# A change to a kernel

A Trainium2 kernel in Tile. Each change is traced through the code before it is run; then its result is given, and at the end why.

## The inputs

From the reference program:

~~~python
D_MODEL = 1024
BATCH = 1
SEQ = 1024
DEPTH = 1
HEAD_DIM = 64
N_ATTN_HEADS = 8
N_KV_GROUPS = 2
HEADS_PER_GROUP = N_ATTN_HEADS // N_KV_GROUPS
ATTN_WIDTH = N_ATTN_HEADS * HEAD_DIM
CONV_WIDTH = D_MODEL - ATTN_WIDTH
KV_WIDTH = N_KV_GROUPS * HEAD_DIM
N_BRANCH = 3
CMP_BLOCK = 32
CMP_STRIDE = 16
CMP_HIDDEN = 4 * HEAD_DIM
SEL_BLOCK = 64
SEL_TOPK = 16
WINDOW = 512
Q_BLOCK = 128
CONV_K = 3
D_FF = 4 * D_MODEL
IN_WIDTH = ATTN_WIDTH + 6 * KV_WIDTH + N_BRANCH * N_ATTN_HEADS + 3 * CONV_WIDTH
EPS = 1e-6
NEG = -1e30
FORCE_BONUS = 1e4
kernel_name = "nsa_shortconv_hymba_trunk"
_drawn_inputs = setup_inputs
def setup_inputs(seed: int = 0) -> dict:
    key = jax.random.key(seed)
    ks = jax.random.split(key, 16)
    f32 = jnp.float32
    def nrm(k, shape, scale):
        return jax.random.normal(k, shape, f32) * scale
    return {
        'x': nrm(ks[0], (BATCH, SEQ, D_MODEL), 1.0),
        'g_mix_norm': 1.0 + nrm(ks[1], (DEPTH, D_MODEL), 0.02),
        'w_in': nrm(ks[2], (DEPTH, D_MODEL, IN_WIDTH), D_MODEL ** -0.5),
        'g_q': 1.0 + nrm(ks[3], (DEPTH, HEAD_DIM), 0.02),
        'g_k': 1.0 + nrm(ks[4], (DEPTH, N_BRANCH, HEAD_DIM), 0.02),
        'pe_cmp': nrm(ks[5], (DEPTH, 2, CMP_BLOCK, HEAD_DIM), 0.1),
        'w_cmp1': nrm(ks[6], (DEPTH, 2, CMP_BLOCK * HEAD_DIM, CMP_HIDDEN), (CMP_BLOCK * HEAD_DIM) ** -0.5),
        'b_cmp1': nrm(ks[7], (DEPTH, 2, CMP_HIDDEN), 0.01),
        'w_cmp2': nrm(ks[8], (DEPTH, 2, CMP_HIDDEN, HEAD_DIM), CMP_HIDDEN ** -0.5),
        'b_cmp2': nrm(ks[9], (DEPTH, 2, HEAD_DIM), 0.01),
        'conv_w': nrm(ks[10], (DEPTH, CONV_K, CONV_WIDTH), CONV_K ** -0.5),
        'g_out': 1.0 + nrm(ks[11], (DEPTH, D_MODEL), 0.02),
        'w_o': nrm(ks[12], (DEPTH, D_MODEL, D_MODEL), (2 * DEPTH * D_MODEL) ** -0.5),
        'g_ffn_norm': 1.0 + nrm(ks[13], (DEPTH, D_MODEL), 0.02),
        'w_up': nrm(ks[14], (DEPTH, D_MODEL, D_FF), D_MODEL ** -0.5),
        'w_down': nrm(ks[15], (DEPTH, D_FF, D_MODEL), (2 * DEPTH * D_FF) ** -0.5),
    }
def setup_inputs(seed=0):
    import zlib
    import numpy as np
    out = dict(_drawn_inputs(seed))
    spreads = {}
    factors = {'g_mix_norm': 2.831,
     'g_q': 8.0,
     'g_k': 8.0,
     'b_cmp1': 8.0,
     'b_cmp2': 8.0,
     'g_out': 4.544,
     'g_ffn_norm': 4.103}
    for name, (base, spread) in spreads.items():
        noise = np.random.default_rng([zlib.crc32(name.encode()), seed]).standard_normal(out[name].shape)
        drawn = base * np.exp(spread * noise) if base else spread * noise
        out[name] = __import__('jax').numpy.asarray(drawn.astype(out[name].dtype))
    for name, factor in factors.items():
        out[name] = (out[name] * factor).astype(out[name].dtype)
    return out
~~~

## The kernel

This version passes the check below. Parts that the changes do not touch are left out, as marked.

~~~python
import heapq
from contextlib import ExitStack
import numpy as np
import concourse.bass as bass
import concourse.tile as tile
from concourse import mybir
from concourse._compat import with_exitstack
F32 = mybir.dt.float32
F32R = mybir.dt.float32r
BF16 = mybir.dt.bfloat16
AF = mybir.ActivationFunctionType
ALU = mybir.AluOpType
AX = mybir.AxisListType
PSUM = bass.MemoryType.PSUM
DRAM = bass.MemoryType.DRAM
P = 128
T = 1024
D = 1024
NT = T // P
KD = D // P
H = 8
G = 2
R = H // G
HD = 64
AW = H * HD
CW = D - AW
# ... lines 27 to 32 left out
QUADS = ((0, 1, 2, 3), (4, 5, 6, 7))
# ... lines 34 to 39 left out
C_KV = AW
C_GATE = AW + 6 * G * HD
C_CONV = C_GATE + 3 * H
# ... lines 43 to 59 left out
    left, right = (side(s) for s in pattern.split("->"))
# ... lines 61 to 77 left out
    def rearrange(self, pattern, **sizes):
        split, order, merged = axes(pattern, self.shadow.shape, sizes)
        s = self.shadow.reshape(split).transpose(order).view()
        s.shape = merged
        return self.step(s, lambda a: a.rearrange(pattern, **sizes))
    def bitcast(self, dt):
        return self.step(self.shadow, lambda a: a.bitcast(dt))
    def unsqueeze(self, k):
        return self.step(np.expand_dims(self.shadow, k), lambda a: a.unsqueeze(k))
    def to_broadcast(self, shape):
        return self.step(np.broadcast_to(self.shadow, shape), lambda a: a.to_broadcast(shape))
# ... lines 89 to 114 left out
        self.base, self.bases, self.raw, self.port, self.plus = None, [], set(), False, 0.0
# ... lines 116 to 123 left out
class Plan:
# ... lines 125 to 144 left out
    def pool(self, **kw):
        outer = self
        class Pool:
            def __enter__(self):
                self.bases, self.real, self.bufs = [], None, kw.get("bufs", 1)
                self.name, self.dram = kw["name"], kw.get("space") == DRAM
                self.psum = kw.get("space") == PSUM
                self.node = outer.pool_node(self.enter)
                return self
            def enter(self):
                self.real_pool = outer.tc.tile_pool(**kw)
                self.real = self.real_pool.__enter__()
            def __exit__(self, *a):
                if outer.done:
                    self.real_pool.__exit__(None, None, None)
                else:
                    n = outer.pool_node(lambda: self.real_pool.__exit__(None, None, None))
                    for b in self.bases:
                        n.preds.update(x.k for x in b.nodes + [b.node])
                    self.bases = None
            def tile(self, shape, dtype, name, tag=None, bufs=None):
                k = dict(name=name)
                if tag is not None:
                    k["tag"] = tag
                if bufs is not None:
                    k["bufs"] = bufs
                b = Base(self, shape, dtype, k)
                ring = outer.rings.setdefault((id(self), tag or name), [bufs or self.bufs])
                b.ring, b.node = ring, outer.node(None, [self.node])
                b.node.base = b
                if len(ring) > 1:
                    b.node.preds.add(ring[-1].node.k)
                ring.append(b)
                outer.bases.append(b)
                self.bases.append(b)
                def make():
                    b.tile = self.real.tile(shape, dtype, **k)
                b.node.do.append(make)
                return View(b, b.shadow, ())
        return Pool()
# ... lines 185 to 190 left out
    def op(self, name, engine, method, a, kw):
        views = [("" if i else "out", v) for i, v in enumerate(a)] + list(kw.items())
        views = [(k, v) for k, v in views if isinstance(v, View)]
        preds, raw, touched = set(), set(), []
# ... lines 195 to 241 left out
    follow = ()
# ... lines 243 to 290 left out
    def schedule(self, weight=lambda n: -.03 * n.k, rings=True):
# ... lines 292 to 341 left out
        while True:
# ... lines 343 to 358 left out
            for e in names:
                if ready[e]:
                    t = free[e]
                elif wait[e]:
# ... lines 363 to 441 left out
def trunk_layer(ctx, tc, x, g_mix_norm, w_in, g_q, g_k, pe_cmp, w_cmp1, b_cmp1, w_cmp2, b_cmp2,
                conv_w, g_out, w_o, g_ffn_norm, w_up, w_down, out):
    plan = Plan(tc)
# ... lines 445 to 449 left out
    conv_w, w_o, w_up, w_down = conv_w[0], w_o[0], w_up[0], w_down[0]
    def pool(stack, name, bufs=1, side=None, space=None):
        kw = {}
        if side is not None:
            kw["side"] = side
        if space is not None:
            kw["space"] = space
        return stack.enter_context(plan.pool(name=name, bufs=bufs, reuse_waits="tile", **kw))
    def tt(eng, o, a, b, op):
        eng.tensor_tensor(o, a, b, op=op)
    def copy_act(o, i, scale=1.0):
        nc.scalar.activation(o, i, AF.Copy, scale=scale)
# ... lines 462 to 464 left out
    def mm3(ps, ah, al, bh, bl, first, last, **kw):
        nc.tensor.matmul(ps, ah, bh, start=first, stop=False, **kw)
        nc.tensor.matmul(ps, ah, bl, start=False, stop=False, **kw)
        nc.tensor.matmul(ps, al, bh, start=False, stop=last, **kw)
    def dup(ap):
        return ap.unsqueeze(1).to_broadcast([P, 2, HD])
    cst = pool(ctx, "cst")
    st = pool(ctx, "st", bufs=3)
    ident = cst.tile([P, P], F32, name="ident")
    nc.gpsimd.memset(ident, 0.0)
    nc.gpsimd.affine_select(out=ident, in_=ident, pattern=[[-1, P]], compare_op=ALU.not_equal, fill=1.0, base=0,
                            channel_multiplier=1)
    mhalf = cst.tile([P, H], F32, name="mhalf")
# ... lines 478 to 481 left out
    nc.scalar.activation(warm, ones, AF.Exp)
    cols = cst.tile([P, 68], F32, name="cols")
    gates = cst.tile([P, NT, G, 3, R], F32, name="gates")
    rconv = cst.tile([P, NT], F32, name="rconv")
    rffn = cst.tile([P, NT], F32, name="rffn")
    qscale = cst.tile([P, H], F32, name="qscale")
    for h in range(H):
        nc.gpsimd.memset(qscale[:, h:h + 1], 0.125 * 2.0 ** (h + 1))
    G_MIX, G_FFN, G_OUT, CONV0, PE0 = 0, 8, 16, 24, 36
    def rsqrt(o, ss, n, scale):
        t = st.tile([P, n], F32, name="rs_t", tag=f"rs{n}")
        nc.vector.tensor_scalar(t, ss, scale, EPS, op0=ALU.mult, op1=ALU.add)
        nc.gpsimd.tensor_tensor(o, t, mhalf[:, :n], op=ALU.pow)
    yacc = {}
    dram = pool(ctx, "dram", space=DRAM)
    kv_d = dram.tile([T, 2 * G * HD], F32, name="kv_d")
# ... lines 498 to 524 stand in the diff
        if alloc is None:
            raw = wp.tile(shape, F32, name="w_raw", bufs=2)
            hi, lo = wp.tile(shape, F32R, name="w_hi"), wp.tile(shape, F32R, name="w_lo")
        else:
            raw, hi, lo = alloc(shape)
        nc.sync.dma_start(raw, src)
        if gcol is None:
            copy_act(hi, raw)
            tt(lo_eng or nc.gpsimd, lo, raw, hi.bitcast(F32), ALU.subtract)
        else:
            for j in range(shape[1]):
                c = cols[:, gcol + j:gcol + j + 1]
                copy_act(hi[:, j], raw[:, j], scale=c)
                nc.vector.scalar_tensor_tensor(lo[:, j], raw[:, j], c, hi[:, j].bitcast(F32),
                                               op0=ALU.mult, op1=ALU.subtract)
        return hi, lo
    wiv = w_in.rearrange("(k p) n -> p k n", p=P)
    def w_chunk(c0, n, lo_eng=None):
        return [w_piece(wiv[:, 2 * j:2 * j + 2, c0:c0 + n], [P, 2, n], gcol=G_MIX + 2 * j)
                for j in range(4)]
    with ExitStack() as a:
        xp = pool(a, "xp", bufs=2, side="right")
        xts = [xp.tile([P, D], F32, name="xt", tag="xt", bufs=8) for _ in range(NT)]
        plan.plus = 100.0
        nc.sync.dma_start(xts[0], x2d[0:P])
        plan.plus = 50.0
# ... lines 551 to 556 left out
        plan.plus = 0.0
        tp = psB.tile([P, 512], F32, name="tp", tag="tr", bufs=3)
        nc.tensor.transpose(tp[:, :68], rows, ident[:68, :68])
        nc.vector.tensor_copy(cols, tp[:, :68])
        def norm_in(tb):
            xt = xts[tb]
            junk = xp.tile([P, D], BF16, name="junk", tag="junk", bufs=1)
            ss = st.tile([P, 1], F32, name="ss")
            nc.scalar.activation(junk, xt, AF.Square, accum_out=ss)
            ri = st.tile([P, 1], F32, name="ri")
            rsqrt(ri, ss, 1, 1.0 / D)
            nc.vector.tensor_scalar(xt, xt, ri, None, op0=ALU.mult)
            for half in range(2):
                tp = psB.tile([P, 4, P], F32, name="tp", tag="tr", bufs=3)
                for j in range(4):
                    k = half * 4 + j
                    nc.tensor.transpose(tp[:, j], xt[:, k * P:(k + 1) * P], ident)
                d = (slice(None), slice(half * 4, half * 4 + 4), slice((tb % 4) * P, (tb % 4 + 1) * P))
                split_psum(hTh[tb // 4][d], hTl[tb // 4][d], tp)
        nc.sync.dma_start(xts[1], x2d[P:2 * P])
        norm_in(0)
        kv_pieces = w_chunk(C_KV, 512)
        for tb in range(2, NT):
            last = nc.sync.dma_start(xts[tb], x2d[tb * P:(tb + 1) * P])
            if tb == 5:
                plan.follow = (last,)
# ... lines 583 to 588 stand in the diff
        pss = [psB.tile([P, 512], F32, name="zp", tag="mm") for _ in tbs]
        for j, (wh, wl) in enumerate(pieces):
            for ps, tb in zip(pss, tbs):
                t = slice((tb % 4) * P, (tb % 4 + 1) * P)
                for i in range(2):
                    k = 2 * j + i
                    mm3(ps[:, :n], hTh[tb // 4][:, k, t], hTl[tb // 4][:, k, t], wh[:, i], wl[:, i],
                        k == 0, k == KD - 1)
# ... lines 597 to 605 stand in the diff
            nc.vector.tensor_reduce(ss, sq.rearrange("p (g d) -> p g d", g=G), axis=AX.X, op=ALU.add)
            ri = st.tile([P, G], F32, name="kri")
            rsqrt(ri, ss, G, 1.0 / HD)
            for g in range(G):
# ... lines 610 to 630 stand in the diff
        plan.follow = ()
        def compress_steps():
            for kv in range(2):
                yield
                ch = cp.tile([P, 16, HD], F32, name="ch")
                for g in range(G):
                    c0 = kv * G * HD + g * HD
                    nc.sync.dma_start(ch[g * 64:(g + 1) * 64],
                                      kv_d[:, c0:c0 + HD].rearrange("(i p) d -> i p d", p=16))
                A = {}
                for half in range(2):
                    A[half] = (cp.tile([P, 8, P], F32R, name=f"ah{half}"), cp.tile([P, 8, P], F32R, name=f"al{half}"))
                for q4 in range(2):
                    yield
                    tp = psB.tile([P, 4, P], F32, name="tp", tag="tr", bufs=3)
                    for j in range(4):
# ... lines 647 to 653 stand in the diff
                        ah, al = A[half]
                        n = P - half
                        d = slice(q4 * 4, q4 * 4 + 4)
                        copy_act(ah[:, d, :n], raw[:, :, half:])
                        tt(nc.gpsimd, al[:, d, :n], raw[:, :, half:], ah[:, d, :n].bitcast(F32), ALU.subtract)
                for half in range(2):
                    if half:
                        for a_ in A[half]:
# ... lines 662 to 677 stand in the diff
                nc.scalar.activation(th, th, AF.Tanh, scale=GELU_C)
                nc.vector.tensor_scalar(hx, hx, 0.5, None, op0=ALU.mult)
                nc.vector.scalar_tensor_tensor(hx, th, 1.0, hx, op0=ALU.add, op1=ALU.mult)
                yield
# ... lines 682 to 699 stand in the diff
                    rsqrt(ri, ss, 1, 1.0 / HD)
                    nc.vector.scalar_tensor_tensor(kcn.rearrange("p (a d) -> p a d", a=2), dup(kc), ri,
                                                   dup(gk_bc[:, 0]), op0=ALU.mult, op1=ALU.mult)
                else:
                    for g in range(G):
                        cps = psB.tile([P, 512], F32, name="cps", tag="mm")
# ... lines 706 to 730 stand in the diff
            nc.scalar.activation(sq, z, AF.Square)
            ss = st.tile([P, H], F32, name="qss")
            nc.vector.tensor_reduce(ss, sq.rearrange("p (h d) -> p h d", h=H), axis=AX.X, op=ALU.add)
            ri = st.tile([P, H], F32, name="qri")
# ... lines 735 to 803 stand in the diff
        KH = [kp.tile([P, KW], F32R, name=f"KH{g}") for g in range(G)]
        KL = kp.tile([P, KW], F32R, name="KL")
        half = [slice(g * HD, (g + 1) * HD) for g in range(G)]
        def split_keys(g, c0, n, ps):
            copy_act(KH[g][:, c0:c0 + n], ps)
            tt(nc.vector, KL[half[g], c0:c0 + n], ps[half[g]], KH[g][half[g], c0:c0 + n].bitcast(F32), ALU.subtract)
        d_sw = kp.tile([P, 1152], F32, name="d_sw")
        d_c = kp.tile([P, 120], F32, name="d_c")
        d_edge = d_sw[:, 512:640]
        for d_, n, step, base in ((d_sw[:, 0:512], 512, 1, -896), (d_sw[:, 512:1152], 640, 1, -512), (d_c, 120, 16, -865)):
            nc.gpsimd.iota(d_, pattern=[[step, n]], base=base, channel_multiplier=-1,
                           allow_small_or_imprecise_dtypes=True)
            nc.gpsimd.affine_select(d_, d_, pattern=[[-step, n]], compare_op=ALU.is_ge, fill=-1e30,
                                    base=-base, channel_multiplier=1)
        nc.gpsimd.affine_select(d_edge, d_edge, pattern=[[1, P]], compare_op=ALU.is_gt, fill=-1e30,
                                base=0, channel_multiplier=-1)
# ... lines 820 to 826 stand in the diff
            split_keys(g, 0, NCMP, tpk[:, 0, g * 64:(g + 1) * 64])
        psB_stack.close()
        cps_stack, psP_stack = ctx.enter_context(ExitStack()), ctx.enter_context(ExitStack())
        psP = pool(psP_stack, "psP", bufs=3, space=PSUM, side="right")
        psC = pool(cps_stack, "psC", space=PSUM, side="right")
        psS_stack = ExitStack()
        psS = pool(psS_stack, "psS", bufs=2, space=PSUM)
        q_load = []
        def scores(tb, g, Qt, filler):
            Qg, Qz = Qt
            W = (tb + 1) * P
            WW = min(W, 640)
            nm = st.tile([P, 3, R], F32, name="nm")
            sm = st.tile([P, 3, R], F32, name="sm")
            pc = pts[g].tile([P, R, NCMP], F32, name="pc", bufs=1)
            Ps = []
            k_w = NCMP + T + W - WW
            N = NCMP + W
            cuts = [N] if N <= 512 else [320, N] if N <= 640 else [N - 512, N] if N <= 1024 else [320, N - 512, N]
            pieces = []
            c0 = 0
            for c1 in cuts:
                parts = [] if c0 else [(0, 0, NCMP, 0)]
                o = max(c0, NCMP)
                parts.append((1, o - NCMP, c1 - o, o - c0))
                pieces.append((c0, c1 - c0, parts))
                c0 = c1
            if WW == 640:
                pieces.append((k_w + 384, 256, [(2, 384, 256, 0)]))
# ... lines 856 to 871 left out
            for sl, r in enumerate(HEADS):
# ... lines 873 to 876 left out
                dst = {0: pc[:, r], 2: pt[:, 0:WW], 1: pt[:, 640:640 + W]}
                seen = set()
                for _, group in banks:
# ... lines 880 to 883 left out
                    for k, m, s0, parts in group:
                        for b, off, n, x in parts:
# ... lines 886 to 889 left out
                            nc.vector.tensor_tensor_reduce(out=dst[b][:, off:off + n], in0=s_[:, s0 + x:s0 + x + n],
                                                           in1=dd[:, d0 + off:d0 + off + n],
                                                           scale=sc, scalar=acc if b in seen else 1e20,
                                                           op0=ALU.add, op1=ALU.min, accum_out=acc)
                            seen.add(b)
                for b in (1, 2):
                    nc.scalar.activation(dst[b], dst[b], AF.Exp, bias=nm[:, b, sl:sl + 1],
                                         scale=-1.0, accum_out=sm[:, b, sl:sl + 1])
# ... lines 898 to 911 left out
            for sl, r in enumerate(HEADS):
                o = dst_w[sl]
                tt(nc.gpsimd, o, o, rr[:, 2, sl:sl + 1].to_broadcast([P, WW]), ALU.mult)
            c = rr[:, 0].rearrange(order, j=2).unsqueeze(3).to_broadcast([P, 2, 2, NCMP])
            tt(nc.gpsimd, pv, pv, c, ALU.mult)
            return (Ps, pc), ra
        def queries(tb):
            Qs = []
            for g in range(G):
                qx = kp.tile([P, R, 2, HD], F32, name="qx", bufs=1)
                q_load.append(nc.sync.dma_start(qx.rearrange("p h a d -> p (h a d)"),
                                                q_d[tb * P:(tb + 1) * P, g * 512:(g + 1) * 512]))
                tp = psP.tile([P, 4, P], F32, name="tpq", tag="pt")
                for r in range(R):
                    nc.tensor.transpose(tp[:, r], qx[:, r].rearrange("p a d -> p (a d)"), ident)
                Qg = kp.tile([P, R, P], F32R, name="Qg", bufs=3)
                Qz = kp.tile([P, R, P], F32R, name="Qz", bufs=2)
                copy_act(Qg, tp)
                nc.gpsimd.memset(Qz[half[1 - g]].bitcast(F32), 0.0)
                nc.gpsimd.tensor_copy(Qz[half[g]], Qg[half[g]])
                Qs.append((Qg, Qz))
            return Qs
        ssc = psS.tile([P, 512], F32, name="s_")[:, :NT]
        plan.plus = -10.0
        for tb in range(NT):
            nc.tensor.matmul(ssc[:, tb:tb + 1], sqs[tb // 4][:, (tb % 4) * P:(tb % 4 + 1) * P], ones,
                             start=True, stop=True)
        plan.plus = 0.0
        rsqrt(rconv, ssc, NT, 1.0 / CW)
# ... lines 941 to 948 stand in the diff
        for it, tb in [*enumerate(ORDER)][6:] + [*enumerate(ORDER)][:6]:
            xt = xq.tile([P, D], F32, name="xt") if it >= 6 else y_tile([P, D], f"y{tb}")
            nc.sync.dma_start(xt, x2d[tb * P:(tb + 1) * P])
            t = slice(tb * P, (tb + 1) * P)
            for nh in range(2):
                n = slice(nh * 512, (nh + 1) * 512)
                tag, bufs = (("ot", 2), ("ot", 2), ("ms", 1))[(it * 2 + nh) % 3]
# ... lines 956 to 962 stand in the diff
                yacc[tb] = xt
            else:
                nc.gpsimd.dma_start(x1_d[tb * P:(tb + 1) * P], xt)
            for i in range(2):
                if kts:
                    k_transposes(*kts.pop(0))
            if it == 3:
                Qn = queries(ORDER[0])
                first = scores(ORDER[0], 0, Qn[0], [])
    b_stack.close()
    e1 = pool(ctx, "e1", side="right")
    with ExitStack() as c_:
        wo_p = pool(c_, "wo_p", bufs=4, side="right")
        pp_ = pool(c_, "pp_", bufs=2, side="right")
        c2 = c_.enter_context(ExitStack())
        pq = pool(c2, "pq", bufs=2, side="right")
        pts.append(pool(c2, "pt1", side="right"))
        wo_pc = []
        VC.append(pq.tile([P, G, P], F32R, name="vco", bufs=1))
        nc.gpsimd.memset(VC[1][:64].bitcast(F32), 0.0)
        copy_act(VC[1][64:], VC[0][:64].bitcast(F32))
        def load_wo():
            for c in range(4):
                wo_pc.append(w_piece(wov[:, c:c + 1], [P, 1, D], gcol=G_OUT + c,
                                     alloc=lambda sh: (e1.tile(sh, F32, name="w_raw", tag="x"), wo_p.tile(sh, F32R, name="w_hi"), wo_p.tile(sh, F32R, name="w_lo"))))
        def weigh(tb, g, probs, rr, osb):
            Ps, pc = probs
            nw = min(tb + 1, 5)
            steps = []
            og = osb[:, g * 256:(g + 1) * 256].rearrange("p (i j d) -> p j i d", i=2, j=2)
            def load(ins):
                n = len(ins)
                tp = psP.tile([P, 4, P], F32, name="tp", tag="pt")[:, :n]
# ... lines 996 to 1023 left out
            def drain(n):
                while len(fifo) > n:
                    ot, first, last, hl, v = fifo.pop(0)
# ... lines 1027 to 1029 left out
            def block(ot, first, last, ins, v):
                hl = load(ins)
# ... lines 1032 to 1041 left out
            steps.append(lambda: drain(0))
# ... lines 1043 to 1045 left out
        def finish(tb, osb):
# ... lines 1047 to 1049 left out
            ri = st.tile([P, 1], F32, name="ri")
            rsqrt(ri, ss, 1, 1.0 / AW)
            tp = psC.tile([P, 4, P], F32, name="tpo", tag="ms", bufs=1)
# ... lines 1053 to 1057 left out
            for nh in range(2):
# ... lines 1059 to 1061 left out
                for c in range(4):
                    wh, wl = wo_pc[c]
# ... lines 1064 to 1082 left out
        for it, tb in enumerate(order):
# ... lines 1084 to 1117 left out
            hop[name] = [pl_.tile([P, 4, 512], F32R, name=f"{name}{q}") for q in "hl"]
        def turn(name, tb, row):
            tp = bank_e("tp").rearrange("p (a b) -> p a b", a=4)
# ... lines 1121 to 1141 left out
        def up_raw(q):
            raw = (ex.tile([P, KD, 2 * P], F32, name="wu", tag="x") if q % 3 == 0 else
                   vp.tile([P, KD, 2 * P], F32, name="wu", tag=("vs", "vw")[q % 3 - 1]))
# ... lines 1145 to 1150 left out
        def split(pair, raw, eng):
            hi, lo = pair
# ... lines 1153 to 1157 left out
        UP = {"A11": ("B11", "X"), "A12": ("B21", "W"), "S2": ("T2", "X"), "S1": ("T1", "Z"), "S3": ("T3", "X"),
# ... lines 1159 to 1161 left out
        def product(A, ps, name):
            wh, wl = [k4(a) for a in w_unit()]
            split((wh, wl), A[name], LO[name])
            b, chain = UP[name]
# ... lines 1166 to 1168 left out
            bh, bl = hop[b]
            for k in range(4):
                mm3(ps[chain], wh[:, k], wl[:, k], bh[:, k], bl[:, k], start and k == 0, k == 3,
                    skip_group_check=True)
# ... lines 1173 to 1187 left out
        for tb in late[:-1]:
            differences(tb)
        for tb in late[:-1]:
# ... lines 1191 to 1206 left out
        for tb in late[:-1]:
            turn("B22", tb, rows[tb][1])
            turn("T4", tb, rows[mate(tb)][1])
        tb = late[-1]
# ... lines 1211 to 1296 left out
    def down_raw(q):
        raw = (vp.tile([P, 2, D], F32, name="wd", tag=("vs", "vw")[q % 2]) if q % 4 < 2 else
# ... lines 1299 to 1320 left out
        X = [None] * 4
# ... lines 1322 to 1355 left out
def kernel(**inputs):
# ... lines 1357 to 1363 left out
    for name in _INS:
        a = _np.ascontiguousarray(inputs[name])
        arrays[f"in_{name}_dram"] = a
        args.append(nc.dram_tensor(f"in_{name}_dram", a.shape, _mybir.dt.from_np(a.dtype), kind="ExternalInput").ap())
    for i, (shape, dtype) in enumerate(_OUTS):
        dt = _mybir.dt.from_np(_np.dtype(dtype))
        args.append(nc.dram_tensor(f"out_{i}_dram", shape, dt, kind="ExternalOutput").ap())
# ... lines 1371 to 1375 left out
~~~

## The check

Each version is built for the chip and then run in the instruction-level simulator with its race detector on. The run must end, and the outputs must be finite and agree with the reference within bounds. A version can fail by a data race, a semaphore race, a deadlock, NaN or inf, wrong values, a read of memory that it has not written, or a refusal by the build. The simulator fills memory that was never written with NaN and refuses most reads of bytes that still belong to an earlier tile. Tile gives a tile its slot at its first write; tiles of one tag take their slots in the order in which the code first writes them, while other ready work may be reordered; a deadlock over slots is found when the kernel is built. The race detector takes semaphore waits and drains, with what follows from them, as order. Queue order serves between TensorE's matmuls and transposes, except in the row-tile case below; on another engine it does not order a compute instruction's write after an earlier compute instruction's read, whatever the distance. It also counts as data races, when nothing orders them, two engines on one PSUM bank and 32-partition quadrant, reads included; two matmuls from different row tiles of one tiling mode into one bank and quadrant; and two Pool instructions in which different Q7 cores both read or both write the same 16 partitions, the cores being counted from each operand's start partition. A wait on an engine's compute instruction covers its earlier compute instructions. Most reads of SBUF or PSUM bytes last written under another tensor's name are refused, padding included.

## Change 1, to the kernel above

~~~diff
--- before.py
+++ after.py
@@ -498,27 +498,23 @@
     q_d = dram.tile([T, 2 * AW], F32, name="q_d")
     x1_d = dram.tile([T, D], F32, name="x1_d")
     x2_d = dram.tile([T, D], F32, name="x2_d")
+    k_d = [dram.tile([T, G * 2 * HD], F32, name=f"k_d{br}") for br in range(2)]
+    v_d = {br: dram.tile([T, G * 2 * HD], F32, name=f"v_d{br}") for br in "sw"}
     u_d = [dram.tile([7, P, 512], F32, name=f"u_d{q}") for q in range(NPAIR)]
-    yp = pool(ctx, "yp")
-    vp = pool(ctx, "vp")
-    def y_tile(shape, name):
-        return yp.tile(shape, F32, name=name, tag="y", bufs=6)
-    V = {br: vp.tile([P, NT, G, 2, HD], F32R, name=f"v{br}", tag=f"v{br}") for br in ("s", "w")}
-    VC = [vp.tile([P, G, P], F32R, name="vc")]
+    lp = pool(ctx, "lp")
+    VC = [lp.tile([P, G, P], F32R, name="vc")]
     nc.gpsimd.memset(VC[0][64:].bitcast(F32), 0.0)
-    us = [y_tile([P, T + 2], f"u{i}") for i in range(2)]
-    kn = [y_tile([P, 2, 2, G, 2 * HD], f"kn{i}") for i in range(4)]
-    tl_stack = ExitStack()
-    tlp = pool(tl_stack, "tlp")
-    kcn = tlp.tile([P, 2 * HD], F32, name="kcn")
-    gq_bc = tlp.tile([P, HD], F32, name="gq_bc")
-    gk_bc = tlp.tile([P, 3, HD], F32, name="gk_bc")
     ht_stack = ExitStack()
     htp = pool(ht_stack, "htp")
     hTh = [htp.tile([P, KD, 512], F32R, name=f"hTh{i}") for i in range(2)]
     hTl = [htp.tile([P, KD, 512], F32R, name=f"hTl{i}") for i in range(2)]
-    b_stack = ExitStack()
-    wp = pool(b_stack, "wp", bufs=6, side="right")
+    b_stack, wp_stack = ExitStack(), ExitStack()
+    twp = pool(b_stack, "twp", side="right")
+    kcn = twp.tile([P, 2 * HD], F32, name="kcn")
+    gq_bc = twp.tile([P, HD], F32, name="gq_bc")
+    gk_bc = twp.tile([P, 3, HD], F32, name="gk_bc")
+    TD = {n: [twp.tile([P, 4, 512], F32R, name=f"{n}{q}") for q in "hl"] for n in ("t1", "t2")}
+    wp = pool(wp_stack, "wp", bufs=4, side="right")
     psB_stack = ExitStack()
     psB = pool(psB_stack, "psB", bufs=5, space=PSUM)
     def w_piece(src, shape, gcol=None, alloc=None, lo_eng=None):
@@ -583,6 +579,8 @@
                 nc.gpsimd.dma_start(gq_bc, g_q.partition_broadcast(P))
                 nc.gpsimd.dma_start(gk_bc, g_k.partition_broadcast(P))
                 plan.follow = ()
+                tt(nc.vector, gk_bc, gk_bc, gq_bc.unsqueeze(1).to_broadcast([P, 3, HD]), ALU.mult)
+                plan.follow = ()
         for tb in range(1, NT):
             norm_in(tb)
     def z_tokens(pieces, tbs, n, steps=iter(()), per=0):
@@ -597,9 +595,47 @@
             for _ in range(per):
                 next(steps, None)
         return list(zip(tbs, pss))
+    tdp = pool(ht_stack, "tdp")
+    TD["t4"] = [tdp.tile([P, 4, 512], F32R, name=f"t4{q}") for q in "hl"]
+    def quarter(i, j):
+        return [a[j][:, 4 * i:4 * i + 4] for a in (hTh, hTl)]
+    TD["b11"], TD["b12"], TD["b21"], TD["b22"] = quarter(0, 0), quarter(0, 1), quarter(1, 0), quarter(1, 1)
+    def split_sum(o, k, raw):
+        hi, lo = [a[:, k] for a in TD[o]]
+        copy_act(hi, raw)
+        tt(nc.vector, lo, raw, hi.bitcast(F32), ALU.subtract)
+    def token_sums(tp_):
+        f = {n: [a.bitcast(F32) for a in TD[n]] for n in TD}
+        for k in range(4):
+            (b11h, b11l), (b12h, b12l), (b21h, b21l), (b22h, b22l) = \
+                [[a[:, k] for a in f[n]] for n in ("b11", "b12", "b21", "b22")]
+            a, b = [tp_.tile([P, 512], F32, name=n, bufs=2) for n in ("ta", "tb")]
+            tt(nc.vector, a, b12h, b11h, ALU.subtract)
+            tt(nc.vector, b, b12l, b11l, ALU.subtract)
+            tt(nc.vector, a, a, b, ALU.add)
+            split_sum("t1", k, a)
+            tt(nc.vector, b, b22h, a, ALU.subtract)
+            tt(nc.vector, b, b, b22l, ALU.add)
+            split_sum("t2", k, b)
+            a = tp_.tile([P, 512], F32, name="ta", bufs=2)
+            tt(nc.vector, a, b21h, b, ALU.subtract)
+            tt(nc.vector, a, a, b21l, ALU.add)
+            split_sum("t4", k, a)
+    def third_sum(tp_):
+        f = {n: [a.bitcast(F32) for a in TD[n]] for n in ("b12", "b22")}
+        for k in range(4):
+            (ah, al), (bh, bl) = [[a[:, k] for a in f[n]] for n in ("b12", "b22")]
+            a, b = [tp_.tile([P, 512], F32, name=n, bufs=1) for n in ("ta", "tb")]
+            tt(nc.vector, a, bh, ah, ALU.subtract)
+            tt(nc.vector, b, bl, al, ALU.subtract)
+            tt(nc.vector, a, a, b, ALU.add)
+            split_sum("b12", k, a)
+    sums_stack = ExitStack()
+    token_sums(pool(sums_stack, "tsp"))
     with ExitStack() as b1:
         zt = pool(b1, "zt", bufs=2, side="right")
-        def k_norm(src, br, dst):
+        def k_norm(src, br, tb):
+            dst = zt.tile([P, G, 2 * HD], F32, name="krow")
             sq = zt.tile([P, G * HD], F32, name="ksq")
             nc.scalar.activation(sq, src, AF.Square)
             ss = st.tile([P, G], F32, name="kss")
@@ -610,21 +646,24 @@
                 nc.vector.scalar_tensor_tensor(dst[:, g].rearrange("p (a d) -> p a d", a=2),
                                                dup(src[:, g * HD:(g + 1) * HD]),
                                                ri[:, g:g + 1], dup(gk_bc[:, br]), op0=ALU.mult, op1=ALU.mult)
+            nc.sync.dma_start(k_d[br - 1][tb * P:(tb + 1) * P], dst.rearrange("p g d -> p (g d)"))
         def v_split(src, br, tb):
-            v = V[br][:, tb]
+            v = zt.tile([P, G, 2, HD], F32R, name="vrow")
             s = src.rearrange("p (g d) -> p g d", g=G)
             copy_act(v[:, :, 0], s)
             tt(nc.gpsimd, v[:, :, 1], s, v[:, :, 0].bitcast(F32), ALU.subtract)
+            nc.sync.dma_start(v_d[br][tb * P:(tb + 1) * P], v.rearrange("p g a d -> p (g a d)").bitcast(F32))
         for tb, ps in (a for tbs in ((0, 1), (2, 3), (4, 5, 6, 7)) for a in z_tokens(kv_pieces, tbs, 512)):
             z = zt.tile([P, 512], F32, name="z")
             copy_act(z, ps)
             nc.scalar.dma_start(kv_d[tb * P:(tb + 1) * P], z[:, 0:256])
-            k_norm(z[:, 256:384], 1, kn[tb // 2][:, tb % 2, 0])
+            k_norm(z[:, 256:384], 1, tb)
             v_split(z[:, 384:512], "s", tb)
+        sums_stack.close()
         cs = b1.enter_context(ExitStack())
         cp = pool(cs, "cp", side="right")
         b1_bc = cp.tile([P, 2, 256], F32, name="b1_bc")
-        b2_bc = tlp.tile([P, 2, HD], F32, name="b2_bc")
+        b2_bc = cp.tile([P, 2, HD], F32, name="b2_bc")
         plan.follow = (last,)
         nc.gpsimd.dma_start(b1_bc, b_cmp1.partition_broadcast(P))
         nc.gpsimd.dma_start(b2_bc, b_cmp2.partition_broadcast(P))
@@ -647,7 +686,7 @@
                         pp = q4 * 4 + j
                         nc.tensor.transpose(tp[:, j], ch[:, 2 * pp:2 * pp + 2], ident)
                     for half in range(2):
-                        raw = zt.tile([P, 4, P], F32, name="araw")
+                        raw = cp.tile([P, 4, P], F32, name="araw", bufs=1)
                         c0 = PE0 + kv * 16 + half * 8 + q4 * 4
                         pe = cols[:, c0:c0 + 4].unsqueeze(2).to_broadcast([P, 4, P])
                         tt(nc.vector, raw, tp, pe, ALU.add)
@@ -662,16 +701,18 @@
                             nc.gpsimd.memset(a_[:, :, P - 1:P].bitcast(F32), 0.0)
                 w1v = w_cmp1[kv].rearrange("(k p) n -> p k n", p=P)
                 hp = psB.tile([P, 512], F32, name="hp", tag="mm")
-                for j in range(4):
+                for j in range(8):
                     yield
-                    wh, wl = w_piece(w1v[:, 4 * j:4 * j + 4], [P, 4, 256], lo_eng=nc.vector)
-                    for i in range(4):
-                        k = 4 * j + i
+                    wh, wl = w_piece(w1v[:, 2 * j:2 * j + 2], [P, 2, 256], lo_eng=nc.vector,
+                                     alloc=lambda sh: [wp.tile(sh, F32, name="w_raw", bufs=2)] +
+                                     [cp.tile(sh, F32R, name="w1" + n, tag="w1", bufs=3) for n in "hl"])
+                    for i in range(2):
+                        k = 2 * j + i
                         ah, al = A[k // 8]
                         mm3(hp[:, :256], ah[:, k % 8], al[:, k % 8], wh[:, i], wl[:, i], k == 0, k == 15)
-                hx = tlp.tile([P, 256], F32, name="hx")
+                hx = cp.tile([P, 256], F32, name="hx")
                 tt(nc.vector, hx, hp[:, :256], b1_bc[:, kv], ALU.add)
-                th = tlp.tile([P, 256], F32, name="th", tag="th")
+                th = cp.tile([P, 256], F32, name="th", tag="th")
                 tt(nc.vector, th, hx, hx, ALU.mult)
                 nc.vector.tensor_scalar(th, th, 0.044715, 1.0, op0=ALU.mult, op1=ALU.add)
                 tt(nc.vector, th, th, hx, ALU.mult)
@@ -682,18 +723,18 @@
                 tp = psB.tile([P, 4, P], F32, name="tp", tag="tr", bufs=3)
                 for j in range(2):
                     nc.tensor.transpose(tp[:, j], hx[:, j * P:(j + 1) * P], ident)
-                hT = tlp.tile([P, 2, P], F32, name="hT", tag="th")
+                hT = cp.tile([P, 2, P], F32, name="hT", tag="th")
                 nc.vector.tensor_copy(hT, tp[:, 0:2])
-                w2 = tlp.tile([P, 2, HD], F32, name="w2")
+                w2 = cp.tile([P, 2, HD], F32, name="w2")
                 nc.sync.dma_start(w2, w_cmp2[kv].rearrange("(j p) d -> p j d", p=P))
                 yield
                 if kv == 0:
                     cps = psB.tile([P, 512], F32, name="cps", tag="mm")
                     for j in range(2):
                         nc.tensor.matmul(cps[:, :HD], hT[:, j], w2[:, j], start=j == 0, stop=j == 1)
-                    kc = tlp.tile([P, HD], F32, name="kc")
+                    kc = cp.tile([P, HD], F32, name="kc")
                     tt(nc.vector, kc, cps[:, :HD], b2_bc[:, 0], ALU.add)
-                    sq = tlp.tile([P, HD], F32, name="kcsq")
+                    sq = cp.tile([P, HD], F32, name="kcsq")
                     ss = st.tile([P, 1], F32, name="ss")
                     nc.scalar.activation(sq, kc, AF.Square, accum_out=ss)
                     ri = st.tile([P, 1], F32, name="ri")
@@ -706,25 +747,13 @@
                         for j in range(2):
                             nc.tensor.matmul(cps[:64, :HD], hT[:, j, g * 64:(g + 1) * 64], w2[:, j],
                                              start=j == 0, stop=j == 1)
-                        vc = tlp.tile([64, HD], F32, name="vcr")
+                        vc = cp.tile([64, HD], F32, name="vcr")
                         tt(nc.vector, vc, cps[:64, :HD], b2_bc[:64, 1], ALU.add)
                         copy_act(VC[0][:64, g, 0:HD], vc)
                         tt(nc.vector, VC[0][:64, g, HD:], vc, VC[0][:64, g, 0:HD].bitcast(F32), ALU.subtract)
         steps = compress_steps()
-        pieces = w_chunk(C_KV + 512, 280)
-        for tb, ps in (a for tbs in QUADS for a in z_tokens(pieces, tbs, 280, steps, 1)):
-            z = zt.tile([P, 512], F32, name="z")
-            copy_act(z[:, :280], ps[:, :280])
-            k_norm(z[:, 0:128], 2, kn[tb // 2][:, tb % 2, 1])
-            v_split(z[:, 128:256], "w", tb)
-            e = st.tile([P, 3 * H], F32, name="ge")
-            nc.scalar.activation(e, z[:, 256:280], AF.Exp, scale=-1.0)
-            for g in range(G):
-                eg = e[:, g * 12:(g + 1) * 12].rearrange("p (i j b) -> p b j i", i=2, b=3)
-                nc.vector.tensor_scalar(gates[:, tb, g].rearrange("p b (j i) -> p b j i", j=2), eg, 1.0, 1e20,
-                                        op0=ALU.add, op1=ALU.min)
         pieces = w_chunk(0, 512, lo_eng=nc.vector)
-        for tb, ps in (a for tbs in QUADS for a in z_tokens(pieces, tbs, 512, steps, 1)):
+        for tb, ps in (a for tbs in (QUADS[1], (0,), (1,), (2,), (3,)) for a in z_tokens(pieces, tbs, 512, steps, 1)):
             z = zt.tile([P, 512], F32, name="z")
             copy_act(z, ps)
             sq = zt.tile([P, 512], F32, name="qsq", bufs=1)
@@ -735,69 +764,182 @@
             rsqrt(ri, ss, H, 1.0 / HD)
             tt(nc.vector, ri, ri, qscale, ALU.mult)
             qn = zt.tile([P, H, 2, HD], F32R, name="qn", bufs=1)
-            for h in range(H):
-                c = slice(h * HD, (h + 1) * HD)
-                nc.vector.scalar_tensor_tensor(z[:, c], z[:, c], ri[:, h:h + 1], gq_bc, op0=ALU.mult, op1=ALU.mult)
+            zh = z.rearrange("p (h d) -> p h d", h=H)
+            tt(nc.vector, zh, zh, ri.unsqueeze(2).to_broadcast([P, H, HD]), ALU.mult)
             for g in range(G):
                 zg = z[:, g * 256:(g + 1) * 256].rearrange("p (r d) -> p r d", r=R)
                 qg = qn[:, g * R:(g + 1) * R]
                 copy_act(qg[:, :, g], zg)
-                tt(nc.gpsimd, qg[:, :, 1 - g], zg, qg[:, :, g].bitcast(F32), ALU.subtract)
+                tt(nc.vector, qg[:, :, 1 - g], zg, qg[:, :, g].bitcast(F32), ALU.subtract)
             nc.sync.dma_start(q_d[tb * P:(tb + 1) * P], qn.rearrange("p h a d -> p (h a d)").bitcast(F32))
         for _ in steps:
             pass
+        cs.close()
+        wc_stack = ExitStack()
+        wc = pool(wc_stack, "wc")
+        pieces = w_chunk(C_KV + 512, 280)
+        for tb, ps in (a for tbs in (QUADS[1], (0, 1), (2,), (3,)) for a in z_tokens(pieces, tbs, 280)):
+            z = zt.tile([P, 512], F32, name="z")
+            copy_act(z[:, :280], ps[:, :280])
+            k_norm(z[:, 0:128], 2, tb)
+            v_split(z[:, 128:256], "w", tb)
+            e = st.tile([P, 3 * H], F32, name="ge")
+            nc.scalar.activation(e, z[:, 256:280], AF.Exp, scale=-1.0)
+            for g in range(G):
+                eg = e[:, g * 12:(g + 1) * 12].rearrange("p (i j b) -> p b j i", i=2, b=3)
+                nc.vector.tensor_scalar(gates[:, tb, g].rearrange("p b (j i) -> p b j i", j=2), eg, 1.0, 1e20,
+                                        op0=ALU.add, op1=ALU.min)
+    wp_stack.close()
+    third_sum(wc)
     with ExitStack() as b2:
         mcp = pool(b2, "mcp", side="right")
         MCh = mcp.tile([P, 4, T], F32R, name="MCh")
         MCl = mcp.tile([P, 4, T], F32R, name="MCl")
         b2z = b2.enter_context(ExitStack())
-        cz = pool(b2z, "cz", bufs=2, side="right")
-        def z_chan(piece, th):
-            wh, wl = piece
-            ps = psB.tile([P, 512], F32, name="zc", tag="mm")
-            for k in range(KD):
-                mm3(ps, wh[:, k], wl[:, k], hTh[th][:, k], hTl[th][:, k], k == 0, k == KD - 1)
-            return ps
-        sqs = [cz.tile([P, 512], F32, name=f"sqs{th}", bufs=1) for th in range(2)]
-        for c in range(4):
-            def cpiece(which):
-                c0 = C_CONV + which * CW + c * P
-                return w_piece(wiv[:, :, c0:c0 + P], [P, KD, P], gcol=G_MIX)
-            u = us[c % 2]
+        cz = pool(b2z, "cz", side="right")
+        sqs = [cz.tile([P, 512], F32, name=f"sqs{th}") for th in range(2)]
+        def us_tile(name):
+            return cz.tile([P, T + 2], F32, name=name, tag="u", bufs=3)
+        def half_tile(name):
+            return cz.tile([P, 512], F32, name=name, tag="ct", bufs=3)
+        def channels(c0, c1):
+            A = {}
+            for j in range(2):
+                raw = wc.tile([P, 4, 2, P], F32, name="wcr", bufs=4)
+                ks = slice(4 * j, 4 * j + 4)
+                if c1 == c0 + P:
+                    nc.sync.dma_start(raw.rearrange("p k i n -> p k (i n)"), wiv[:, ks, c0:c0 + 2 * P])
+                else:
+                    for i, c in enumerate((c0, c1)):
+                        nc.sync.dma_start(raw[:, :, i], wiv[:, ks, c:c + P])
+                for k in range(4):
+                    copy_act(raw[:, k], raw[:, k], scale=cols[:, G_MIX + 4 * j + k:G_MIX + 4 * j + k + 1])
+                A[f"A1{j + 1}"], A[f"A2{j + 1}"] = raw[:, :, 0], raw[:, :, 1]
+            PART = {"A11": ("b11", "X"), "S1": ("t1", "Z"), "S2": ("t2", "X"), "A12": ("b21", "W"),
+                    "S3": ("b12", "X"), "S4": ("b22", "Z"), "A22": ("t4", "X")}
+            ps = {}
+            for name, (b, chain) in PART.items():
+                hi, lo = [wc.tile([P, 4, P], F32R, name=f"wcu{q}", bufs=3) for q in "hl"]
+                copy_act(hi, A[name])
+                tt(nc.vector, lo, A[name], hi.bitcast(F32), ALU.subtract)
+                if name == "A11":
+                    tt(nc.vector, A["A11"], A["A11"], A["A21"], ALU.subtract)
+                    tt(nc.vector, A["A21"], A["A21"], A["A22"], ALU.add)
+                    A["S3"], A["S1"] = A["A11"], A["A21"]
+                    A["S2"] = wc.tile([P, 4, P], F32, name="wcs", bufs=1)
+                    tt(nc.vector, A["S2"], A["A22"], A["S3"], ALU.subtract)
+                if name == "A12":
+                    tt(nc.vector, A["A12"], A["A12"], A["S2"], ALU.subtract)
+                    A["S4"] = A["A12"]
+                if chain not in ps:
+                    ps[chain] = psB.tile([P, 512], F32, name="z" + chain, tag="mm")
+                bh, bl = TD[b]
+                for k in range(4):
+                    mm3(ps[chain], hi[:, k], lo[:, k], bh[:, k], bl[:, k], k == 0 and name in ("A11", "A12", "S1"),
+                        k == 3, skip_group_check=True)
+                yield name, ps[chain]
+        def u_pair(c):
+            u = us_tile("u")
+            u0, u1 = u[:, 2:514], u[:, 514:1026]
             nc.vector.memset(u[:, 0:2], 0.0)
-            piece = cpiece(0)
-            for th in range(2):
-                ps = z_chan(piece, th)
-                copy_act(u[:, 2 + th * 512:2 + (th + 1) * 512], ps)
-            piece = cpiece(1)
-            for th in range(2):
-                ps = z_chan(piece, th)
-                a = u[:, 2 + th * 512:2 + (th + 1) * 512]
-                tt(nc.vector, a, ps, a, ALU.mult)
-            piece = cpiece(2)
-            next(steps, None)
+            for name, ps in channels(C_CONV + c * P, C_CONV + CW + c * P):
+                if name == "A11":
+                    copy_act(u0, ps)
+                elif name == "A12":
+                    tt(nc.vector, u0, ps, u0, ALU.add)
+                elif name == "S2":
+                    copy_act(u1, ps)
+                elif name == "S1":
+                    a = half_tile("ca")
+                    copy_act(a, ps)
+                elif name == "S3":
+                    tt(nc.vector, a, ps, a, ALU.add)
+                elif name == "S4":
+                    tt(nc.vector, u1, ps, u1, ALU.add)
+                    tt(nc.gpsimd, u1, u1, a, ALU.mult)
+                else:
+                    tt(nc.vector, u0, ps, u0, ALU.mult)
+            v = us_tile("cv")
             cw = [cols[:, CONV0 + j * 4 + c:CONV0 + j * 4 + c + 1] for j in range(3)]
             for th in range(2):
                 o = th * 512
-                v = cz.tile([P, 512], F32, name="cv", bufs=1)
-                nc.vector.tensor_scalar(v, u[:, o:o + 512], cw[0], None, op0=ALU.mult)
+                vh = v[:, o:o + 512]
+                nc.vector.tensor_scalar(vh, u[:, o:o + 512], cw[0], None, op0=ALU.mult)
                 for j in (1, 2):
-                    nc.vector.scalar_tensor_tensor(v, u[:, o + j:o + j + 512], cw[j], v,
-                                                   op0=ALU.mult, op1=ALU.add)
-                ps = z_chan(piece, th)
-                tt(nc.vector, v, ps, v, ALU.mult)
-                copy_act(MCh[:, c, o:o + 512], v)
-                tt(nc.gpsimd, MCl[:, c, o:o + 512], v, MCh[:, c, o:o + 512].bitcast(F32), ALU.subtract)
-                ceng = nc.vector if c == 3 else nc.gpsimd
-                if c == 0:
-                    tt(nc.gpsimd, sqs[th], v, v, ALU.mult)
+                    nc.vector.scalar_tensor_tensor(vh, u[:, o + j:o + j + 512], cw[j], vh, op0=ALU.mult, op1=ALU.add)
+            return v
+        def conv_out(c, th, vh):
+            t = slice(th * 512, (th + 1) * 512)
+            copy_act(MCh[:, c, t], vh)
+            tt(nc.gpsimd, MCl[:, c, t], vh, MCh[:, c, t].bitcast(F32), ALU.subtract)
+            ceng = nc.vector if c >= 2 else nc.gpsimd
+            if th not in squared:
+                squared.append(th)
+                tt(nc.gpsimd, sqs[th], vh, vh, ALU.mult)
+            else:
+                tt(ceng, vh, vh, vh, ALU.mult)
+                tt(ceng, sqs[th], sqs[th], vh, ALU.add)
+        wov = w_o.rearrange("(k p) n -> p k n", p=P)
+        wo_raw, squared = [], []
+        for c in (0, 2):
+            vs = [u_pair(c + i) for i in range(2)]
+            v = [[a[:, th * 512:(th + 1) * 512] for th in range(2)] for a in vs]
+            for name, ps in channels(C_CONV + 2 * CW + c * P, C_CONV + 2 * CW + (c + 1) * P):
+                if name == "A11":
+                    t0 = half_tile("c0")
+                    copy_act(t0, ps)
+                    for i in range(2 * c):
+                        raw = us_tile("wor")[:, :D] if i == 2 else wc.tile([P, D], F32, name="wor", tag="wcr", bufs=4)
+                        nc.sync.dma_start(raw, wov[:, 4 + i])
+                        wo_raw.append(raw)
+                elif name == "A12":
+                    tt(nc.vector, t0, ps, t0, ALU.add)
+                    tt(nc.gpsimd, v[0][0], v[0][0], t0, ALU.mult)
+                    conv_out(c, 0, v[0][0])
+                elif name == "S2":
+                    t1 = half_tile("c1")
+                    copy_act(t1, ps)
+                elif name == "S1":
+                    a = half_tile("ca")
+                    copy_act(a, ps)
+                elif name == "S3":
+                    tt(nc.vector, a, ps, a, ALU.add)
+                    tt(nc.gpsimd, v[1][1], v[1][1], a, ALU.mult)
+                    conv_out(c + 1, 1, v[1][1])
+                elif name == "S4":
+                    tt(nc.vector, t1, ps, t1, ALU.add)
+                    tt(nc.gpsimd, v[0][1], v[0][1], t1, ALU.mult)
+                    conv_out(c, 1, v[0][1])
                 else:
-                    tt(ceng, v, v, v, ALU.mult)
-                    tt(ceng, sqs[th], sqs[th], v, ALU.add)
+                    tt(nc.vector, v[1][0], ps, v[1][0], ALU.mult)
+                    conv_out(c + 1, 0, v[1][0])
+        pieces = []
+        for c in range(4):
+            hi, lo = [a[:, 2 * (c % 2):2 * (c % 2) + 2] for a in TD[("t2", "t1")[c // 2]]]
+            g = cols[:, G_OUT + 4 + c:G_OUT + 5 + c]
+            r = wo_raw[c].rearrange("p (j n) -> p j n", j=2)
+            for j in range(2):
+                copy_act(hi[:, j], r[:, j], scale=g)
+                nc.vector.scalar_tensor_tensor(lo[:, j], r[:, j], g, hi[:, j].bitcast(F32), op0=ALU.mult, op1=ALU.subtract)
+            pieces.append((hi, lo))
         tpk = psB.tile([P, 4, P], F32, name="tpk", tag="tr", bufs=3)
         nc.tensor.transpose(tpk[:, 0], kcn, ident)
+        wc_stack.close()
         ht_stack.close()
-        tl_stack.close()
+        yp = pool(ctx, "yp")
+        vp = pool(ctx, "vp")
+        def y_tile(shape, name):
+            return yp.tile(shape, F32, name=name, tag="y", bufs=6)
+        V = {br: vp.tile([P, NT, G, 2, HD], F32R, name=f"v{br}", tag=f"v{br}") for br in "sw"}
+        kn = {}
+        for br in range(2):
+            for qd in range(2):
+                kn[br, qd] = y_tile([P, 4, G, 2 * HD], f"kn{br}{qd}")
+                nc.sync.dma_start(kn[br, qd].rearrange("p t g d -> p t (g d)"),
+                                  k_d[br][qd * 512:(qd + 1) * 512].rearrange("(t p) n -> p t n", p=P))
+        for br in "sw":
+            nc.sync.dma_start(V[br].rearrange("p t g a d -> p t (g a d)").bitcast(F32),
+                              v_d[br].rearrange("(t p) n -> p t n", p=P))
         kp_stack = ExitStack()
         kp = pool(kp_stack, "kp")
         KW = NCMP + 2 * T
@@ -820,7 +962,7 @@
         def k_transposes(g, br, qd):
             tp = psP.tile([P, 4, P], F32, name="tp", tag="pt")
             for j in range(4):
-                nc.tensor.transpose(tp[:, j], kn[qd * 2 + j // 2][:, j % 2, br, g], ident)
+                nc.tensor.transpose(tp[:, j], kn[br, qd][:, j, g], ident)
             c0 = NCMP + br * T + qd * 512
             split_keys(g, c0, 512, tp.rearrange("p a b -> p (a b)"))
         for g in range(G):
@@ -941,8 +1083,6 @@
         b2z.close()
         pts = [pool(kp_stack, "pt0")]
         xq = pool(b2, "xq", bufs=1, side="right")
-        wov = w_o.rearrange("(k p) n -> p k n", p=P)
-        pieces = [w_piece(wov[:, 4 + c:5 + c], [P, 1, D], gcol=G_OUT + 4 + c) for c in range(4)]
         kts = [(i % 2, i // 2 % 2, i // 4) for i in range(8)]
         for i in range(4):
             k_transposes(*kts.pop(0))
@@ -956,7 +1096,7 @@
                 ps = psC.tile([P, 512], F32, name="wc", tag=tag, bufs=bufs)
                 for c in range(4):
                     wh, wl = pieces[c]
-                    mm3(ps, MCh[:, c, t], MCl[:, c, t], wh[:, 0, n], wl[:, 0, n], c == 0, c == 3)
+                    mm3(ps, MCh[:, c, t], MCl[:, c, t], wh[:, nh], wl[:, nh], c == 0, c == 3)
                 nc.vector.scalar_tensor_tensor(xt[:, n], ps, rconv[:, tb:tb + 1], xt[:, n],
                                                op0=ALU.mult, op1=ALU.add)
             if it < 6:
~~~

### Trace

1. The diff, hunk by hunk.
 - Pools: `k_d` and `v_d` enter DRAM. `yp` and `vp` leave the start. `VC` moves to `lp`. `twp` (right) holds `kcn`, `gq_bc`, `gk_bc` and `t1`/`t2`. `wp` goes from 6 to 4 bufs on its own stack.
 - `gk_bc` is multiplied by `gq_bc`.
 - `t4`, `quarter`, `token_sums` and `third_sum` are new.
 - `k_norm` and `v_split` store rows to DRAM.
 - Compression tiles move to `cp`, and `w_cmp1` comes in 8 pieces, tag `w1`.
 - The query loop changes order and drops `gq_bc`; the 280-column pass moves after it, beside `wc`.
 - The convolution projections use seven products, tags `wcr`, `wcu*`, `u`, `ct`, `mm`.
 - `w_o` pieces land in `t2`/`t1`.
 - `yp`/`vp` reopen; `kn` and `V` are reloaded; the `kn` and `wl` indices change.

2. Is moving `g_q` onto the keys right? A score sums q·gq·k·gk over `HD`. The query line now multiplies only by `ri.unsqueeze(2)`. All three rows of `gk_bc` carry gq, and branches 0, 1 and 2 each use it once. The `tt` stands before the first `k_norm`. `gk_bc` and `gq_bc` are written by DMAs that Tile orders ahead of it. Closed.

3. Do the token sums match the seven products? `quarter(i, j)` is k-half i, token half j. t1 = b12−b11. t2 = b22−t1. t4 = b21−t2. `third_sum` makes b12 := b22−b12.
 Weights: `A11 := A11−A21` is S3; `A21 := A21+A22` is S1; S2 = A22−S3 = A21+A22−A11; `A12 := A12−S2` is S4. Each in-place update follows the hi/lo split of the value it replaces.
 Chain X after S2 holds A11·b11+S2·t2 = U2; after S3 it is U3; after A22 it is U3+A22·(b21−t2), which is C21. W is A12·b21. Z is S1·t1, then plus S4·b22. C11 = P1+P2, C12 = U2+Z, C22 = U3+P5. The signs agree.

4. `u_pair` consumers: `u0` = P1, plus W gives C11. `u1` takes U2, plus Z gives C12. `a` takes P5 at S1, and at S3 becomes C22. `u1*=a` pairs second-half tokens, and `u0*=X` pairs C21. The output stage maps C11, C22, C12 and C21 to `v[0][0]`, `v[1][1]`, `v[0][1]` and `v[1][0]`. All are correct.

5. Does a start flag spoil a partial sum? Starts occur only at k==0 for A11, A12 and S1, the first use of X, W and Z. Each chain is its own `[P,512]` tile, one bank, so no other group's start clears it. The Trainium skill's PSUM page says that a matmul without `first_mm` adds where the bit is set, that ScalarE and VectorE accesses leave the bits alone, and that a synchronised read mid-group is allowed. `skip_group_check=True` is passed through `**kw`. Three `mm` tiles fit in five. Tile orders reads against later writes.

6. Does `third_sum` overwrite b12 too early? The queries, kv and 280-column `z_tokens` all precede it in the code, as do the `token_sums` reads of old b12. After it only S3 uses b12. Per k, both raw values go through `ta`/`tb` before the split. Closed by tile history.

7. Slot cycles. At c=2, `range(4)` writes wor0, wor1 and wor3 into `wcr` (4 slots) while two weight tiles of `channels` live: a demand of five. wor3 must wait for the first weight tile, last read through S3. Those reads are on ScalarE and VectorE and need nothing from wor3's DMA, and no later `wcr` tile is wanted by them. No cycle.
 wor2 in `u`: u2, cv2, u3, cv3, wor with 3 slots. It takes u3's slot, or at worst waits for cv2, which does not need it.
 `ct`: c0, ca, c1 is exactly 3.
 `w1`: pair n is 2 slots, the next hi the third, the next lo waits for pair n's matmuls. Those do not depend on it.
 `wp` with 4: a `w_chunk` is 4 pieces; the next chunk waits on the previous one's matmuls, earlier in code.

8. Space, within 5 KiB, in bytes.
 Compression phase: left `lp` 1024 + `htp` 65536 + `tdp` 16384 = 82944. Right `twp` 34304 + `wp` 40960 + `zt` 15360 + `cp` 34560 = 125184. Total 208128 beside `cst`/`st`.
 280-column phase after `cs.close()`: `wc` = 16384+12288+2048+4096 = 34816; with `zt` still open: 82944+34816+34304+40960+15360 = 208384.
 The passing version's own compression phase was `yp` 24768 + `vp` 17408 + `tlp` 5376 + `htp` 65536 + `wp` 57344 + `zt` 15360 + `cp` 22528 = 208320. The new 280-column phase is 64 bytes more. Printed `cst`/`st` tiles come to about 3.5 KB, so the total of that phase is near 211900 of about 212,800. Some `st` tiles may stand in lines left out; the printed ones fit.
 Convolution phase: 117760 left, 34304+32768+22624 right = 207456, less.

9. Stack order: `tsp` closes before `wc` opens; `wc` closes before `tdp`/`htp`; on the right `cp`, `zt`, `wp` close in that order, then `mcp` and `cz` stand over `twp`. `t1`/`t2`, holding the `w_o` pieces, live until `b_stack.close()`. `kcn` outlives its transpose.

10. Reads of written bytes. `u` columns 0:2 are memset and 2:1026 copied before the taps reach 1026. `cv` is written and read to 1024. `sqs[1]` is first written at S3 through `squared`, and S4 then adds. `kn[br, qd][:, j, g]` is token tile 4qd+j, branch index br−1 at the store. `V` reloads the same (g a d) layout, with both sides F32. `wl[:, nh]` matches `r` split as (j n). DRAM store to load is a tile dependency.

11. Operand legality. New GpSimd operations (`u1*=a`, `v*=t`, squares) have only SBUF operands. VectorE operations take one PSUM input each. DMA touches SBUF and DRAM only.
 The `y` tag: 4 `kn` plus the first two y tiles fill 6 slots; all eight `k_transposes` are issued by the end of `it==7`, so the remaining y tiles get slots.

12. Weighing. No ordering, value or initialisation fault was found. The riskiest new access is wor3's write into `wcr`, closed because S1 and S3, which free its slot, do not depend on it; next is the 208384-byte phase, closed by the limit of about 212,800 on the printed tiles. The forecast is a pass, with space the residual doubt.

Verdict before the run: it passes the check (chance of passing: 82 in 100).

### Result

The version passed the check.

## Why change 1 passed

A near version read memory that it had not written, or went out of bounds:

~~~text
RuntimeError: Attempt to read data for sbuf tensor sqs1_2070 (id: 418) accessed memory that's potentially conflicting with
  - w_lo_1473 (line 181, id: 324)
~~~

From that version to this one:

~~~diff
--- before.py
+++ after.py
@@ -771,5 +771,5 @@
                 qg = qn[:, g * R:(g + 1) * R]
                 copy_act(qg[:, :, g], zg)
-                tt(nc.gpsimd, qg[:, :, 1 - g], zg, qg[:, :, g].bitcast(F32), ALU.subtract)
+                tt(nc.vector, qg[:, :, 1 - g], zg, qg[:, :, g].bitcast(F32), ALU.subtract)
             nc.sync.dma_start(q_d[tb * P:(tb + 1) * P], qn.rearrange("p h a d -> p (h a d)").bitcast(F32))
         for _ in steps:
@@ -874,5 +874,6 @@
             tt(nc.gpsimd, MCl[:, c, t], vh, MCh[:, c, t].bitcast(F32), ALU.subtract)
             ceng = nc.vector if c >= 2 else nc.gpsimd
-            if c == 0:
+            if th not in squared:
+                squared.append(th)
                 tt(nc.gpsimd, sqs[th], vh, vh, ALU.mult)
             else:
@@ -880,5 +881,5 @@
                 tt(ceng, sqs[th], sqs[th], vh, ALU.add)
         wov = w_o.rearrange("(k p) n -> p k n", p=P)
-        wo_raw = []
+        wo_raw, squared = [], []
         for c in (0, 2):
             vs = [u_pair(c + i) for i in range(2)]
~~~

The place most easily broken is the running sum of squares. `channels` yields in `PART` order: A11, S1, S2, A12, S3, S4, A22. In the first pass (c = 0) that calls `conv_out(0, 0, ...)` at A12, `conv_out(1, 1, ...)` at S3, `conv_out(0, 1, ...)` at S4 and `conv_out(1, 0, ...)` at A22. The first call for `th` = 1 therefore has channel block 1, not 0.

The near version opened a sum with `if c == 0:`. At S3 it took the `else` branch, whose `tt(ceng, sqs[th], sqs[th], vh, ALU.add)` reads `sqs[1]` before any write. `cz` is opened after `wp_stack.close()`, and the message shows the tile over bytes last held by `w_lo`. The rule that a read of another tensor's bytes is refused comes from the stated check and the message.

Here `if th not in squared:` makes the first traced call for each half write the tile: A12 for `sqs[0]`, S3 for `sqs[1]`. Each half's other three calls add to it, ordered by Tile's tile dependencies. By the code, the near version on a chip would add to stale bytes, then S4's write would discard block 1's term, leaving `rconv` wrong (not run).

The trace in hindsight. The forecast was right. Step 10 decided it: "`sqs[1]` is first written at S3 through `squared`, and S4 then adds", which is exactly the point where the near version failed. Steps 3 and 4 give the right product algebra and destinations. One sentence of step 3 is too broad: "Each in-place update follows the hi/lo split of the value it replaces" holds for `A11` and `A12`, but the raw `A21` is never split. That does no harm, because no product in `PART` uses `A21` alone and `A11 - A21` is taken before `A21` is overwritten. The byte totals recount to 208128, 208384, 208320 and 207456. The roughly 3.5 KB for `cst`/`st` in step 8 rested partly on left-out lines; the pass settles that the build finds space. It also settles, for this build, step 7's slot cycles with five `wcr` tiles wanted on four slots. No second fault was named.

To carry over. When a change reorders which partial results finish first, list the calls that reach each accumulator in issue order and check that its initialising branch is taken by the first of them, rather than by a fixed channel index.
